# PSUM banks and step schedule of the background modulation sums (`Bg`) during the attention phase

A Trainium2 kernel in Tile, reviewed for correctness before it was run.

## The reference

~~~python
import jax, jax.numpy as jnp
from jax import lax
import numpy as np
D_MODEL = 1024
BATCH = 1
SEQ = 512
DEPTH = 2
CHUNK = 64
N_MIXERS = 2
N_SB_LAYERS = (DEPTH + 1) // 2
N_TM_LAYERS = DEPTH // 2
SB_HEADS = 16
SB_HEAD_DIM = D_MODEL // SB_HEADS
SB_QBLOCK = 128
TM_CHUNK = 128
TM_GROUPS = 8
TM_GROUP_DIM = D_MODEL // TM_GROUPS
D_FF = -(-8 * D_MODEL // (3 * 256)) * 256
EPS = 1e-6
kernel_name = "hybrid_stickbreak_tokenmlp_swiglu"
def rms_norm(x, g):
    xf = x.astype(jnp.float32)
    y = xf * lax.rsqrt(jnp.mean(xf * xf, axis=-1, keepdims=True) + EPS)
    return (y * g.astype(jnp.float32)).astype(x.dtype)
def layer_norm(x, g):
    xf = x.astype(jnp.float32)
    mu = jnp.mean(xf, axis=-1, keepdims=True)
    xc = xf - mu
    y = xc * lax.rsqrt(jnp.mean(xc * xc, axis=-1, keepdims=True) + EPS)
    return (y * g.astype(jnp.float32)).astype(x.dtype)
def ada_modulation(c, w, b):
    m = jax.nn.silu(c) @ w + b
    shift, scale, gate = jnp.split(m, 3, axis=-1)
    return shift[:, None, :], scale[:, None, :], gate[:, None, :]
def stick_breaking_attention(q, k, v):
    S = q.shape[2]
    scale = SB_HEAD_DIM ** -0.5
    outs = []
    for qb in range(S // SB_QBLOCK):
        q0 = qb * SB_QBLOCK
        kend = q0 + SB_QBLOCK
        z = jnp.einsum('bhtd,bhsd->bhts', q[:, :, q0:kend], k[:, :, :kend]).astype(jnp.float32) * scale
        t_idx = q0 + jnp.arange(SB_QBLOCK)[:, None]
        s_idx = jnp.arange(kend)[None, :]
        before = s_idx < t_idx
        log_beta = jax.nn.log_sigmoid(z)
        log_1m = jnp.where(before, jax.nn.log_sigmoid(-z), 0.0)
        later = lax.cumsum(log_1m, axis=3, reverse=True) - log_1m
        a = jnp.where(before, jnp.exp(log_beta + later), 0.0)
        outs.append(jnp.einsum('bhts,bhsd->bhtd', a.astype(v.dtype), v[:, :, :kend]))
    return jnp.concatenate(outs, axis=2)
def stick_breaking_mixer(h, w_qkv, w_o):
    B, S, D = h.shape
    qkv = (h @ w_qkv).reshape(B, S, 3, SB_HEADS, SB_HEAD_DIM)
    q = qkv[:, :, 0].transpose(0, 2, 1, 3)
    k = qkv[:, :, 1].transpose(0, 2, 1, 3)
    v = qkv[:, :, 2].transpose(0, 2, 1, 3)
    o = stick_breaking_attention(q, k, v)
    return o.transpose(0, 2, 1, 3).reshape(B, S, D) @ w_o
def token_mixing_mixer(h, w_in, ln_g, w_s, b_s, w_out):
    B, S, D = h.shape
    uv = jax.nn.gelu(h @ w_in)
    u, v = jnp.split(uv, 2, axis=-1)
    v = layer_norm(v, ln_g)
    n = S // TM_CHUNK
    v = v.reshape(B, n, TM_CHUNK, TM_GROUPS, TM_GROUP_DIM)
    pos = jnp.arange(TM_CHUNK)
    chunk_causal = (pos[:, None] // CHUNK) >= (pos[None, :] // CHUNK)
    ws = jnp.where(chunk_causal[None], w_s, 0.0).astype(v.dtype)
    sv = jnp.einsum('gts,bnsgc->bntgc', ws, v) + b_s.T[None, None, :, :, None]
    y = u * sv.reshape(B, S, D)
    return y @ w_out
def swiglu(h, w_gate, w_up, w_down):
    return (jax.nn.silu(h @ w_gate) * (h @ w_up)) @ w_down
def setup_inputs(seed: int = 0) -> dict:
    key = jax.random.key(seed)
    ks = jax.random.split(key, 24)
    D = D_MODEL
    def nrm(k, shape, s):
        return jax.random.normal(k, shape, jnp.float32) * s
    return {
        "x": nrm(ks[0], (BATCH, SEQ, D), 1.0),
        "c": nrm(ks[1], (BATCH, D), 1.0),
        "mix_ada_w": nrm(ks[2], (DEPTH, D, 3 * D), 0.5 * D ** -0.5),
        "mix_ada_b": nrm(ks[3], (DEPTH, 3 * D), 0.02),
        "mix_pre_g": 1.0 + nrm(ks[4], (DEPTH, D), 0.02),
        "mix_post_g": 1.0 + nrm(ks[5], (DEPTH, D), 0.02),
        "sb_w_qkv": nrm(ks[6], (N_SB_LAYERS, D, 3 * D), D ** -0.5),
        "sb_w_o": nrm(ks[7], (N_SB_LAYERS, D, D), D ** -0.5),
        "tm_w_in": nrm(ks[8], (N_TM_LAYERS, D, 2 * D), D ** -0.5),
        "tm_ln_g": 1.0 + nrm(ks[9], (N_TM_LAYERS, D), 0.02),
        "tm_w_s": nrm(ks[10], (N_TM_LAYERS, TM_GROUPS, TM_CHUNK, TM_CHUNK), TM_CHUNK ** -0.5),
        "tm_b_s": 1.0 + nrm(ks[11], (N_TM_LAYERS, TM_GROUPS, TM_CHUNK), 0.02),
        "tm_w_out": nrm(ks[12], (N_TM_LAYERS, D, D), D ** -0.5),
        "ffn_ada_w": nrm(ks[13], (DEPTH, D, 3 * D), 0.5 * D ** -0.5),
        "ffn_ada_b": nrm(ks[14], (DEPTH, 3 * D), 0.02),
        "ffn_pre_g": 1.0 + nrm(ks[15], (DEPTH, D), 0.02),
        "ffn_post_g": 1.0 + nrm(ks[16], (DEPTH, D), 0.02),
        "ffn_w_gate": nrm(ks[17], (DEPTH, D, D_FF), D ** -0.5),
        "ffn_w_up": nrm(ks[18], (DEPTH, D, D_FF), D ** -0.5),
        "ffn_w_down": nrm(ks[19], (DEPTH, D_FF, D), D_FF ** -0.5),
    }
def reference(x, c, mix_ada_w, mix_ada_b, mix_pre_g, mix_post_g, sb_w_qkv, sb_w_o,
              tm_w_in, tm_ln_g, tm_w_s, tm_b_s, tm_w_out, ffn_ada_w, ffn_ada_b,
              ffn_pre_g, ffn_post_g, ffn_w_gate, ffn_w_up, ffn_w_down):
    for i in range(DEPTH):
        shift, scale, gate = ada_modulation(c, mix_ada_w[i], mix_ada_b[i])
        h = rms_norm(x, mix_pre_g[i]) * (1.0 + scale) + shift
        j = i // N_MIXERS
        if i % N_MIXERS == 0:
            y = stick_breaking_mixer(h, sb_w_qkv[j], sb_w_o[j])
        else:
            y = token_mixing_mixer(h, tm_w_in[j], tm_ln_g[j], tm_w_s[j], tm_b_s[j], tm_w_out[j])
        x = x + gate * rms_norm(y, mix_post_g[i])
        shift, scale, gate = ada_modulation(c, ffn_ada_w[i], ffn_ada_b[i])
        h = rms_norm(x, ffn_pre_g[i]) * (1.0 + scale) + shift
        y = swiglu(h, ffn_w_gate[i], ffn_w_up[i], ffn_w_down[i])
        x = x + gate * rms_norm(y, ffn_post_g[i])
    return x
_drawn_inputs = setup_inputs
def setup_inputs(seed=0):
    import zlib
    import numpy as np
    out = dict(_drawn_inputs(seed))
    spreads = {}
    factors = {'mix_pre_g': 5.84,
     'mix_post_g': 6.536,
     'tm_ln_g': 59.49,
     'tm_b_s': 52.241,
     'ffn_pre_g': 5.039,
     'ffn_post_g': 22.288}
    for name, (base, spread) in spreads.items():
        noise = np.random.default_rng([zlib.crc32(name.encode()), seed]).standard_normal(out[name].shape)
        drawn = base * np.exp(spread * noise) if base else spread * noise
        out[name] = __import__('jax').numpy.asarray(drawn.astype(out[name].dtype))
    for name, factor in factors.items():
        out[name] = (out[name] * factor).astype(out[name].dtype)
    return out
~~~

## The kernel before

This version passed the check below.

Parts that the change does not touch are left out, as marked.

~~~python
from contextlib import ExitStack
import numpy as np
import concourse.bass as bass
import concourse.tile as tile
from concourse import mybir
from concourse._compat import with_exitstack
F32 = mybir.dt.float32
F32R = mybir.dt.float32r
AF = mybir.ActivationFunctionType
ALU = mybir.AluOpType
P = 128
T = 512
NT = T // P
D = 1024
KD = D // P
DFF = 2816
KF = DFF // P
NPAIR = 8
EPS = 1e-6
NF = KF // 2
PAIRS = (tuple(range(NF)), (2, 4, 0, 6, 7, 1, 9, 10, 3, 5, 8))
SEVEN = ((2, 4, 6, 7, 9), (2, 4, 6, 7, 9, 10))
NLAST = 3
@with_exitstack
def trunk(ctx: ExitStack, tc: tile.TileContext, A: dict, out: bass.AP):
    nc = tc.nc
    consts = ctx.enter_context(tc.tile_pool(name="consts", bufs=1))
    wraw = ctx.enter_context(tc.tile_pool(name="wraw", bufs=2))
    wpool = ctx.enter_context(tc.tile_pool(name="wpool", bufs=5))
    adas = ctx.enter_context(tc.tile_pool(name="adas", bufs=1))
    npool = ctx.enter_context(tc.tile_pool(name="npool", bufs=2))
    small = ctx.enter_context(tc.tile_pool(name="small", bufs=4))
    s4 = ctx.enter_context(tc.tile_pool(name="s4", bufs=28))
    dram = ctx.enter_context(tc.tile_pool(name="dram", bufs=1, space=bass.MemoryType.DRAM))
    psum = ctx.enter_context(tc.tile_pool(name="psum", bufs=1, space=bass.MemoryType.PSUM))
# ... lines 36 to 41 left out
    def slot(dt, name, a=2, b=512):
        return s4.tile([P, a, b], dt, tag="s4", name=nm(name))
    def bank(name, tag="b"):
        return psum.tile([P, 512], F32, tag=tag, bufs=6 if tag == "b" else 2, name=nm(name))
# ... lines 46 to 62 left out
    def order(b, before):
        tc.add_manual_dep(
# ... lines 65 to 96 left out
    def wload():
# ... lines 98 to 101 left out
        raw = wraw.tile([P, a, b], F32, tag="raw", name=nm("raw"))
# ... lines 103 to 128 left out
    def wtile(a, b):
        turn[0] = (turn[0] + 1) % sum(c for _, c in wpools)
        pool = wpools[0][0] if turn[0] < wpools[0][1] else wpools[1][0]
        return (
            pool.tile([P, a, b], F32R, tag="wh", name=nm("wh")),
            pool.tile([P, a, b], F32R, tag="wl", name=nm("wl")),
        )
    def block_loads(idx):
        x = wraw.tile([P, KD, P], F32, tag="raw", name=nm("rawx"))
        y = fwork["raw"].tile([P, KD, P], F32, tag="raw2", name=nm("rawy"))
# ... lines 139 to 141 left out
    def blocks(xr, yr):
# ... lines 143 to 145 left out
        b21 = [fp.tile([P, 4, P], F32R, tag=f"b21{i}", name=nm("b21")) for i in range(2)]
        split(b21[0][:], b21[1][:], yr[:, 0:4, :])
        f13 = fp.tile([P, KD, P], F32, tag="f13", name=nm("f13"))
# ... lines 149 to 156 left out
        f24 = fp.tile([P, KD, P], F32, tag="f24", bufs=1, name=nm("f24"))
# ... lines 158 to 161 left out
        def half(t, i):
            return lambda k: (t[0][:, 4 * i + k, :], t[1][:, 4 * i + k, :])
        return {
            "B11": half(x, 0), "B22": half(x, 1), "B21": half(b21, 0),
            "T1": half(t13, 0), "T3": half(t13, 1), "T2": half(t24, 0), "T4": half(t24, 1),
        }
    def down_blocks(raw):
        h, l = wtile(4, 256)
        split(h[:, 0:3, :], l[:, 0:3, :], raw[:, 0:3, :])
        f = fwork["pool"].tile([P, 4, 256], F32, tag="f24", bufs=1, name=nm("f"))
# ... lines 172 to 178 left out
        W = {n: (h[:, i, :], l[:, i, :]) for i, n in enumerate(("B11", "B21", "B22"))}
# ... lines 180 to 192 left out
    NH = 3
    NU = 5
# ... lines 195 to 228 left out
    st0 = tc.tile_pool(name="st0", bufs=1)
    stp = st0.__enter__()
    def ada0_raw(b, q):
        nk, n = (4, 256) if b < 2 else (2, 512)
        raw = stp.tile([P, nk, n], F32, tag="ra", bufs=8, name=nm("ada0"))
        load(raw[:], A["ada0s"][b, q] if b < 2 else A["ada0p"][b - 2, q])
        return raw
    cT = consts.tile([P, KD], F32, name="cT")
    load(cT[:], A["c"])
    x0, a0 = [], []
    for tt in range(NT):
# ... lines 240 to 242 left out
        if tt == 0:
            identt = consts.tile([P, P], F32, name="identt")
            load(identt[:], A["consts"][:, 0, :])
            cols = consts.tile([P, 4, KD], F32, name="cols")
# ... lines 247 to 253 left out
    ones_r = consts.tile([P, P], F32R, name="ones")[:]
    epsb = consts.tile([P, 1], F32, name="epsb")
    dve.memset(epsb[:], EPS)
    oneb = consts.tile([P, 2], F32, name="oneb")
# ... lines 258 to 260 left out
    sc = consts.tile([P, KD], F32, name="sc")
# ... lines 262 to 270 left out
    class Bg:
        def __init__(self, *parts, slots=0, lag=None, gap=2):
            self.slots = slots
            self.lag = slots if lag is None else lag
            self.gap = gap
            self.bank = lambda: bank("adaps", "p")
            self.parts = [
                (n, int(s), int(s) + (n != "G"), {"G": 2, "A": 1, "B": 0}[n]) for n, s in parts
            ]
            self.gen = self.run()
        def run(self):
            for name, at, s, part in self.parts:
# ... lines 283 to 287 left out
                for k in range(KD + self.lag):
                    if k < KD:
                        if self.slots:
                            raw = slot(F32, "rawada", 1, D)[:, 0, :]
                        else:
                            raw = fwork["raw"].tile([P, D], F32, tag="raw2", name=nm("rawada"))[:]
# ... lines 294 to 298 left out
            for name, at, s, part in self.parts:
# ... lines 300 to 304 left out
                for b in range(2):
                    c = slice(b * 512, (b + 1) * 512)
                    h = adas.tile([P, 512], F32R, tag="acch", name=nm("acch"))
                    l = adas.tile([P, 512], F32R, tag="accl", name=nm("accl"))
                    split(h[:], l[:], acc[:, c])
                    for _ in range(self.gap):
                        yield
                    ps = self.bank()
                    mm(ps[:], ones_r, h[:], True, False, last_tp[0])
                    mm(ps[:], ones_r, l[:], False, True)
# ... lines 315 to 320 left out
        def step(self, n=1):
            while n and next(self.gen, self) is not self:
                n -= 1
            return n
    def rms(part, first=None):
        bias = epsb
        if first is not None:
            bias = small.tile([P, 1], F32, tag="ss", name=nm("ss"))
            dve.tensor_scalar(bias[:], first, 1.0 / D, EPS, ALU.mult, ALU.add)
        sd = small.tile([P, 1], F32, tag="sd", name=nm("sd"))
        last_sqrt[0] = act.activation(sd[:], part, AF.Sqrt, bias=bias[:], scale=1.0 / D)
        r = small.tile([P, 1], F32, tag="r", name=nm("r"))
# ... lines 333 to 344 left out
    def boundary(s, tt, y, xin, hT, S, tag):
        halves = [slice(0, 512), slice(512, D)]
        sq = [small.tile([P, 1], F32, tag=f"sq{hf}", name=nm("sq")) for hf in range(2)]
        t = npool.tile([P, D], F32, tag="n", name=nm("t"))
# ... lines 349 to 356 left out
        xd[tt] = dram.tile([P, D], F32, tag=f"x{tt}", bufs=2, name=nm("xd"))
        nc.gpsimd.dma_start(out=xd[tt][:], in_=x)
        sx = small.tile([P, 1], F32, tag="sx", name=nm("sx"))
# ... lines 360 to 365 left out
        for q in range(2):
            ps = bank("tp", tag)
            for k in range(4):
                kk = q * 4 + k
# ... lines 370 to 380 left out
            late.append(a)
        return lambda: sums(S, tt, late)
    def sums(S, tt, a):
        if S is None or tt < 2:
# ... lines 385 to 389 left out
        f, g = [npool.tile([P, 2, 4, P], F32, tag="n", name=nm("fs")) for _ in range(2)]
# ... lines 391 to 402 left out
    def x_load(tt):
        t = slot(F32, "x", 1, D)[:, 0, :]
        load(t, xd[tt][:] if tt in xd else A["x"][tt * P : (tt + 1) * P, :])
        return t
    def out_proj(s, nk, get_act, wkey, J, bg, hT, nxt=(), pre=None, S=None, steps=0, bg2=None):
        last = 0 if steps else 3
        mid = min(nk - J, -(-8 * len(bg.parts) // steps) + 1) if steps else None
        yp = None
        y = [[None, None] for _ in range(NT)]
        def step(k, tt, a, w, halves=(0, 1)):
            for hf in halves:
                if k == 0 or k == mid and tt == last:
                    y[tt][hf] = bank("y", "p" if tt == last else "b")
                mm3(
                    y[tt][hf][:],
# ... lines 418 to 427 left out
        for k in range(nk - J):
            a = get_act(k)
            w = pre["w"][k] if k < npre else wget(wkey(k))
            for tt in range(NT):
                if k >= npre or tt not in pre["y"]:
                    step(k, tt, a, w)
            bg.step(steps)
            if bg2 is not None and mid is not None and k >= mid:
                bg2.step(1)
            if k + 1 == mid:
                yp = slot(F32, "yp")
                for hf in range(2):
                    act.activation(yp[:, hf, :], y[last][hf][:], AF.Copy)
                bg.step(99)
        bg.step(99)
        tail = [
            (k, get_act(k), wget(wkey(k), J + 1 if k == nk - J else 0))
# ... lines 445 to 473 left out
    def sqrt_table():
        with tc.issue_after(last_act[0].ins):
            nc.scalar.preload_act_table_set("sqrt_and_others")
    bg0, bg = Bg("G0", slots=3, gap=1), Bg("A0", "B0", lag=1, gap=1)
    def ada_step(n=1):
        bg.step(bg0.step(n))
    add = consts.tile([P, KD, 2], F32, name="add")
    dve.tensor_copy(add[:, :, 1], cols[:, 1, :])
    dve.tensor_scalar(add[:, :, 0], cols[:, 0, :], 1.0, None, ALU.add)
    mul = consts.tile([P, KD, 2], F32, name="mul")
# ... lines 484 to 486 left out
    def norm0(tt):
        xt = x0[tt]
        junk = npool.tile([P, D], F32, tag="n", name=nm("junk"))
        sx = small.tile([P, 1], F32, tag="sx", name=nm("sx"))
# ... lines 491 to 494 left out
    def turn0(tt):
        xt = x0[tt]
        for q in range(2):
            ps = bank("tp0")
            for k in range(4):
                kk = q * 4 + k
# ... lines 501 to 509 left out
    U = [[slot(F32R, "U", 4, 256) for _ in range(NT)] for _ in range(2)]
# ... lines 511 to 520 left out
    TURNS = (2, 3, 0, 1)
# ... lines 522 to 536 left out
    def ada0_sum(raws, n, nk, tag="acch"):
        acc = adas.tile([P, 512], F32, tag=tag, name=nm("acc"))
# ... lines 539 to 543 left out
    def cols0(k):
        ps = bank("ab0", "p")
        mm(ps[:, 0:4], ident, add[:, k : k + 2, :].rearrange("p n a -> p (n a)"), True, False)
        return ps
    def sums0(ps, acc, k):
        for i in range(4):
            mm(ps[:, i : i + 1], acc[:, i * P : (i + 1) * P], onec, False, i == 3)
        ab = small.tile([P, 2, 2], F32, tag="ab", name=nm("ab"))
# ... lines 552 to 555 left out
    def row0(raws):
        ps = bank("ab0", "p")
        for q, raw in enumerate(raws):
            for k in range(4):
                mm(ps[0:1, :256], sc[:, q * 4 + k : q * 4 + k + 1], raw[:, k, :], q + k == 0, q * 4 + k == 7)
        row = stp.tile([P, 256], F32, tag="row", bufs=2, name=nm("row"))
        dve.tensor_copy(row[0:1, :], ps[0:1, :256])
        ps = bank("ab0", "p")
        for i in range(2):
            mm(ps[:, i : i + 1], row[0:1, i * P : (i + 1) * P], oneb[0:1, 0:1], True, True)
        return ps
    def scales(ps, k):
        ab = small.tile([P, 2, 2], F32, tag="ab", name=nm("ab"))
# ... lines 569 to 594 left out
    wqk0.append(wget(("wqk", 0, 0), 0))
    vb = [bank("v0") for _ in range(NT)]
    pq0, pk0 = bank("pq"), bank("pk")
    v_step(vb, 0, 0, wv0[0])
    h0(scales(ab1, 1), 0, 1)
    wqk0.append(wget(("wqk", 0, 1), 0))
    wload()
    acc = ada0_sum(a2, 512, 2)
    for b in range(1, 4):
        ps = cols0(2 * b)
        if b > 1:
            v_step(vb, 0, 2 * b - 2, wv0[b - 1])
        qk0_step(2 * b - 2)
        an = [ada0_raw(b + 2, q) for q in range(4)] if b < 3 else []
        if b == 1:
            v_step(vb, 0, 1, wv0[0])
        ab = sums0(ps, acc, 2 * b)
        h0(ab, 0, 2 * b)
        wv0.append(wget(("wv", 0, b), 0))
        h0(ab, 1, 2 * b + 1)
        if b < 3:
            wload()
            acc = ada0_sum(an, 512, 2, ("acch", "accl")[b % 2])
        if b > 1:
            v_step(vb, 0, 2 * b - 1, wv0[b - 1])
        if b == 2:
            bg0.step(3)
        qk0_step(2 * b - 1)
        if b == 3:
            bg0.step(1)
    for k in (6, 7):
        v_step(vb, 0, k, wv0[3])
        bg0.step(1)
        qk0_step(k)
        bg0.step(1)
    cc = stp.tile([P, P], F32, name="cc")
    load(cc[:], A["consts"][:, 2, :])
    act.activation(ones_r, cc[:], AF.Copy)
    st0.__exit__(None, None, None)
    fwork["raw"] = ctx.enter_context(tc.tile_pool(name="wraw2", bufs=2))
    vf0 = v_evac(vb, lambda: slot(F32, "vf"))
    vs0 = [slot(F32, "vs") for _ in range(2)]
    vs0 = {tt: shifted(vf0, tt, vs0[tt // 2][:, tt % 2, :]) for tt in TURNS}
    o8 = []
    with tc.tile_pool(name="att", bufs=1) as att, tc.tile_pool(name="att2", bufs=2) as att2:
        qk = {}
        def evac_q(i, pq):
            q = slot(F32R, "q")
            act.activation(q[:, 0, :], pq[:], AF.Copy, scale=0.125)
            dve.scalar_tensor_tensor(
                q[:, 1, :], pq[:], 0.125, q[:, 0, :].bitcast(F32), ALU.mult, ALU.subtract
            )
            qk[i] = [q]
        def evac_k(i, pk):
            kt = slot(F32R, "k")
            split(kt[:, 0, :], kt[:, 1, :], pk[:])
            qk[i].append(kt)
        early = {"y": {3: [None, None], 2: [None, None]}, "w": []}
        def filler():
            for i in range(1, NPAIR):
                for e, evac in enumerate((evac_q, evac_k)):
                    pb = bank("pqk", "p")
                    w = wget(("wqk", i, e))
                    for k in range(KD):
                        h, l = hTk(hT, k, 0, T)
                        mm3(pb[:], w[0][:, k, :], w[1][:, k, :], h, l, k == 0, k == KD - 1)
                        if k == KD - 1:
                            evac(i, pb)
                        yield
            early["w"].extend(wget(("wo", k)) for k in range(NEARLY))
            for tt, y in early["y"].items():
                tok = slice(tt * P, (tt + 1) * P)
                for k, w in enumerate(early["w"]):
                    for hf in range(2):
                        if k == 0:
                            y[hf] = bank("y", "p" if tt == 3 else "b")
                        c = slice(hf * 512, (hf + 1) * 512)
                        mm3(
                            y[hf][:], o8[k][:, 0, tok], o8[k][:, 1, tok],
                            w[0][:, 0, c], w[1][:, 0, c], k == 0, False,
                        )
                        yield
        NEARLY = 4
        FIRST = (8, 9)
        FILLS = (2, 3, 2, 2, 2, 2, 3)
        LAST = (2, 2, 2, 2, 2, 1, 1), (1, 2, 1, 1, 1, 1, 1), (2, 0, 2, 0, 2, 2, 0)
        fgen = filler()
        def fill(n, at=None):
            for j in range(n):
                next(fgen, None)
                if at is not None and j in [min(a, n - 1) for a in at]:
                    ada_step()
        B31, B2, B0 = (3, 1), (2,), (0,)
        gaps = {}
        for js in (B31, B2, B0):
            at, n = {}, 0
            for h in range(2):
                for j in js:
                    at[h, j] = n
                    n += T - P * j + 1
            t = att.tile([P, -(-n // 16) * 16], F32, name=nm("ones"))[:, : n - 1]
            nc.gpsimd.memset(t, 0.0)
            for o in at.values():
                if o:
                    nc.gpsimd.memset(t[:, o - 1 : o], 1.0)
                load(t[:, o : o + P], A["consts"][:, 1, :])
            gaps[js] = t, at, n - 1
        g = att.tile([P, 1040], F32, name="ga")
        nc.gpsimd.memset(g[:], 0.0)
        left = {True: [att.tile([P, 1040], F32, name=nm("left")) for _ in range(3)],
                False: [att.tile([P, 528], F32, name=nm("left"))]}
        def attend(i):
            weights, fs = {}, []
            vhf = i // 4
            def layout(js):
                offs, N = {}, 0
                for j in js:
                    offs[j] = N
                    N += T - P * j
                return offs, N
            def scores(js):
                q, kt = qk[i]
                offs, N = layout(js)
                for j in js:
                    o, n = offs[j], T - P * j
                    js_ = slice(j * P, (j + 1) * P)
                    for t, (a, b) in enumerate(((0, 0), (0, 1), (1, 0))):
                        for h in range(2):
                            hr = slice(64 * h, 64 * h + 64)
                            mm(
                                zb[h][:, o : o + n], q[hr, a, js_], kt[hr, b, j * P : T],
                                j == js[0] and t == 0, t == 2,
                            )
                tri, at, M = gaps[js]
                free = left[js[0] != 2]
                r = free.pop(0)
                free.append(r)
                with tc.issue_after(table.ins):
                    for h in range(2):
                        for j in js:
                            o, n = at[h, j], T - P * j
                            last_act[0] = act.activation(
                                g[:, o : o + n], zb[h][:, offs[j] : offs[j] + n], AF.Sigmoid, scale=-1.0
                            )
                dve.tensor_tensor_scan(r[:, :M], g[:, :M], tri, 1.0, ALU.mult, ALU.max)
                for h in range(2):
                    for j in js:
                        weights[h, j] = r, at[h, j]
            turned = {}
            def flip(blocks, h):
                ps = tw[h]
                n = 0
                for jj, js in blocks:
                    for j in js:
                        r, o = weights[h, j]
                        o += (jj - j) * P
                        transpose(ps[:, n : n + P], r[:, o : o + P])
                        n += P
                ar = att2.tile([P, 2, T], F32R, tag="ar", name=nm("ar"))
                act.activation(ar[:, 0, :n], ps[:, :n], AF.Identity, bias=minus)
                dve.scalar_tensor_tensor(
                    ar[:, 1, :n], ps[:, :n], 1.0, ar[:, 0, :n].bitcast(F32),
                    ALU.subtract, ALU.subtract,
                )
                turned[blocks[0][0], h] = ar
            def values(blocks, h, stop):
                ar = turned[blocks[0][0], h]
                start = blocks is LATE
                n = 0
                for jj, js in blocks:
                    w = len(js) * P
                    for e in range(2):
                        mm(
                            av[h][:, js[0] * P : js[0] * P + w],
                            U[vhf][jj][:, i % 4, h * P : (h + 1) * P], ar[:, e, n : n + w],
                            start and n + e == 0, stop and jj == 3 and e == 1,
                        )
                    n += w
            def gather():
                f = slot(F32, "of", 1, 512)[:, 0, :]
                fs.append(f)
                for h in range(2):
                    main, cross = [slice(64 * e, 64 * e + 64) for e in (h, 1 - h)]
                    act.activation(f[main, :], av[h][cross, :], AF.Copy)
                for h in range(2):
                    main = slice(64 * h, 64 * h + 64)
                    dve.tensor_tensor(f[main, :], av[h][main, :], f[main, :], ALU.add)
            def part():
                o = slot(F32R, "o")
                o8.append(o)
                split(o[:, 0, :], o[:, 1, :], fs[0])
            return scores, flip, values, gather, part
        with tc.issue_after(last_sqrt[0].ins):
            table = nc.scalar.preload_act_table_set("sigmoid_and_others")
        pe["chain"] = True
        evac_q(0, pq0)
        evac_k(0, pk0)
        LATE = ((2, (2,)), (3, (2, 3)))
        EARLY = ((0, (0,)), (1, (0, 1))), ((2, (0, 1)), (3, (0, 1)))
        vb = [bank("v1") for _ in range(NT)]
        zb = [bank("z") for _ in range(2)]
        bg0.bank = bg.bank = lambda: zb[0]
        cur = attend(0)
        for k in range(KD):
            if k % 2 == 0:
                wv = wget(("wv", 1, k // 2))
            v_step(vb, 1, k, wv)
            if k in (3, 5):
                cur[0](B31 if k == 3 else B2)
            if k in (1, 2, 6):
                ada_step()
            if k > 3:
                tt = TURNS[k - 4]
                u_step(vf0, 0, tt, vs0[tt])
        vf1 = v_evac(vb, lambda: npool.tile([P, 2, 512], F32, tag="n", name=nm("vf")))
        def shifted1(n):
            vs = att.tile([P, 512], F32, tag="vs", name=nm("vs"))
            return shifted(vf1, TURNS[n], vs[:])
        vs1 = shifted1(0)
        dve.chain = True
        tw = [bank("tw") for _ in range(2)]
        av = [bank("av") for _ in range(2)]
        fill(3, (1,))
        cur[0](B0)
        for n in FIRST:
            fill(n, (0, 2, 4, 6))
        for i in range(NPAIR):
            scores, flip, values, gather, part = cur
            more = i + 1 < NPAIR
            F = iter(FILLS if i < 5 else LAST[i - 5])
            flip(LATE, 0)
            flip(LATE, 1)
            if i:
                last_part()
            fill(next(F))
            if more:
                cur = attend(i + 1)
                cur[0](B31)
            fill(next(F), (1,))
            values(LATE, 0, False)
            values(LATE, 1, False)
            fill(next(F))
            flip(EARLY[0], 0)
            flip(EARLY[0], 1)
            if i < 4:
                u_step(vf1, 1, TURNS[i], vs1)
                vs1 = shifted1(i + 1) if i < 3 else None
            fill(next(F))
            if more:
                cur[0](B2)
            fill(next(F), (1,))
            values(EARLY[0], 0, False)
            values(EARLY[0], 1, False)
            flip(EARLY[1], 0)
            flip(EARLY[1], 1)
            fill(next(F))
            if more:
                cur[0](B0)
            fill(next(F), (1,) if i > 3 else ())
            values(EARLY[1], 0, True)
            values(EARLY[1], 1, True)
            gather()
            last_part = part
        last_part()
        for _ in fgen:
            pass
        ada_step(99)
        pe["chain"] = dve.chain = False
    wpool2 = ctx.enter_context(tc.tile_pool(name="wpool2", bufs=1))
    wpools.append((wpool2, 1))
    def act_split(src):
        t = slot(F32R, "as")
        split(t[:, 0, :], t[:, 1, :], src)
        return t[:, 0, :], t[:, 1, :]
    jpool = ctx.enter_context(tc.tile_pool(name="jpool", bufs=1))
    junk = jpool.tile([P, D], F32, name="junk")
    fpool = ctx.enter_context(tc.tile_pool(name="fpool", bufs=2))
    fwork["pool"] = fpool
    class Ffn:
        def __init__(self, s, li, hT, S):
            self.s, self.li, self.hT, self.S = s, li, hT, S
            self.act = []
            self.ws = {}
        def w(self, f, look):
            if f not in self.ws:
                self.ws[f] = [wget(("wgu", self.li, f, e), look) for e in range(2)]
            return self.ws[f]
        def unit(self, f, lo, n, look=3):
            w = self.w(f, look)
            g = bank("gu")
            gp, up = g[:, :n], g[:, n:]
            for pb, ww in ((gp, w[0]), (up, w[1])):
                for k in range(KD):
                    h, l = hB(self.hT, k, lo, n)
                    mm3(pb, ww[0][:, k, :], ww[1][:, k, :], h, l, k == 0, k == KD - 1)
            def evac():
                if f // 2 == len(self.act):
                    self.act.append(slot(F32, "act"))
                st = fpool.tile([P, 768], F32, tag="e", name=nm("silu"))
                last_act[0] = act.activation(st[:, :n], gp, AF.Silu)
                dve.tensor_tensor(
                    self.act[f // 2][:, f % 2, lo : lo + n], st[:, :n], up, ALU.mult
                )
            return evac
        def first(self):
            return [lambda f=f: self.unit(f, 0, 256, 2) for f in range(NH)]
        def seven(self, f):
            W = wget(("blocks", (self.li, f - NH)), 1)
            R1, R2, R3 = [bank(n)[:, :256] for n in ("r1", "r2", "r3")]
            S = {n: (lambda k, t=self.S[n]: (t[0][:, k, :], t[1][:, k, :])) for n in "1234"}
            S["A11"] = lambda k: hB(self.hT, k, 0, 256)
            S["A12"] = lambda k: hB(self.hT, k + 4, 0, 256)
            S["A22"] = lambda k: hB(self.hT, k + 4, 256, 256)
            def product(o, a, b, start, stop):
                for k in range(4):
                    h, l = S[a](k)
                    wh, wl = W[b](k)
                    mm3(o, wh, wl, h, l, start and k == 0, stop and k == 3)
            e = fpool.tile([P, 3, 256], F32, tag="e", name=nm("e"))
            gu = npool.tile([P, 2, T], F32, tag="n", name=nm("gu"))
            lo, hi = slice(0, 256), slice(256, T)
            s1, u1, s5 = [e[:, i, :] for i in range(3)]
            product(R1, "A11", "B11", True, False)
            act.activation(s1, R1, AF.Copy)
            product(R2, "A12", "B21", True, True)
            dve.tensor_tensor(gu[:, 0, lo], R2, s1, ALU.add)
            product(R3, "1", "T1", True, False)
            act.activation(s5, R3, AF.Copy)
            product(R1, "2", "T2", False, False)
            act.activation(u1, R1, AF.Copy)
            product(R3, "4", "B22", False, True)
            dve.tensor_tensor(gu[:, 1, lo], R3, u1, ALU.subtract)
            product(R1, "3", "T3", False, False)
            dve.tensor_tensor(gu[:, 1, hi], s5, R1, ALU.subtract)
            def rest():
                product(R1, "A22", "T4", False, True)
                act.activation(gu[:, 0, lo], gu[:, 0, lo], AF.Silu)
                last_act[0] = act.activation(gu[:, 0, hi], R1, AF.Silu)
                if f // 2 == len(self.act):
                    self.act.append(slot(F32, "act"))
                dve.tensor_tensor(
                    self.act[f // 2][:, f % 2, :], gu[:, 0, :], gu[:, 1, :], ALU.mult
                )
            return rest
        def units(self, bg0):
            for f in range(NH):
                self.unit(f, 256, 256)()
            for f in range(NH, KF):
                self.seven(f)()
                if f % 3:
                    bg0.step(1)
            bg0.step(99)
        def run(self, bg0, bg, bg2, steps, nhT, nxt, nS=None):
            self.units(bg0)
            out_proj(
                self.s, KF, lambda k: act_split(self.act[k // 2][:, k % 2, :]),
                lambda k: ("wdown", k), 4, bg, nhT, nxt, None, nS, steps, bg2,
            )
        def last(self, bg0):
            self.units(bg0)
            G = ada["G", 3].rearrange("p (h q c) -> p h q c", h=2, q=2)
            kept = {}
            def operands(q, p):
                a = self.act[p]
                t = slot(F32R, "ah"), slot(F32R, "al")
                split(t[0][:], t[1][:], a[:])
                def A(e, c):
                    return lambda s: [
                        u[:, c, s * 256 + e * P : s * 256 + e * P + P] for u in t
                    ]
                ops = {f"A{e + 1}{c + 1}": A(e, c) for e in range(2) for c in range(2)}
                if p not in SEVEN[q]:
                    return ops
                if p not in kept:
                    f = slot(F32, "S", 4, 256)
                    kept[p] = f
                    v = a[:].rearrange("p c (s e t) -> p c s e t", s=2, e=2)
                    S1, S2, S3, S4 = [
                        f[:, i, :].rearrange("p (s t) -> p s t", s=2) for i in range(4)
                    ]
                    dve.tensor_tensor(S1, v[:, 0, :, 1, :], v[:, 1, :, 1, :], ALU.add)
                    dve.tensor_tensor(S2, S1, v[:, 0, :, 0, :], ALU.subtract)
                    dve.tensor_tensor(S3, v[:, 0, :, 1, :], v[:, 0, :, 0, :], ALU.subtract)
                    dve.tensor_tensor(S4, v[:, 1, :, 0, :], S2, ALU.subtract)
                f = kept[p]
                g = slot(F32R, "Sh", 4, 256), slot(F32R, "Sl", 4, 256)
                split(g[0][:], g[1][:], f[:])
                def S(i):
                    return lambda s: [u[:, i, s * P : (s + 1) * P] for u in g]
                ops.update({f"S{i + 1}": S(i) for i in range(4)})
                return ops
            def eight(p, O, W, banks, s, es, start):
                w = [[t[:, 2 * c : 2 * c + 2, :] for t in W] for c in range(2)]
                for e in es:
                    for c in range(2):
                        h, l = O[f"A{e + 1}{c + 1}"](s)
                        o = banks["XY"[e], s][:].rearrange("p (h c) -> p h c", h=2)
                        mm3(o, h, l, w[c][0], w[c][1], start and c == 0, False)
            SUMS = (
                ("Z", 0, "A11", "B11"), ("W", 0, "S1", "T1"), ("Z", 1, "S2", "T2"),
                ("W", 1, "S3", "T3"), ("X", 0, "A12", "B21"), ("X", 1, "S4", "B22"),
                ("Y", 0, "A22", "T4"),
            )
            def seven(O, W, banks, fresh):
                for n, i, a, b in SUMS:
                    for s in range(2):
                        h, l = O[a](s)
                        mm3(
                            banks[n, s][:, i * 256 : (i + 1) * 256], h, l, *W[b],
                            (n, s) in fresh, False,
                        )
                        fresh.discard((n, s))
            def common(banks):
                us = []
                for s in range(2):
                    u = fpool.tile([P, 4, 256], F32, tag="f13", name=nm("u"))
                    z = [banks["Z", s][:, i * 256 : (i + 1) * 256] for i in range(2)]
                    w = [banks["W", s][:, i * 256 : (i + 1) * 256] for i in range(2)]
                    act.activation(u[:, 0, :], z[0], AF.Copy)
                    dve.tensor_tensor(u[:, 3, :], z[1], u[:, 0, :], ALU.add)
                    dve.tensor_tensor(u[:, 1, :], w[0], u[:, 3, :], ALU.add)
# ... lines 1016 to 1019 left out
            def whole(us, banks, tt, q):
# ... lines 1021 to 1024 left out
                sq = small.tile([P, 1], F32, tag=f"sq{q}{tt}", bufs=1, name=nm("sq"))
# ... lines 1026 to 1032 left out
            O = operands(0, PAIRS[0][0])
            for q in range(2):
                banks = {(n, s): bank(n, "p" if n == "W" else "b") for n in "ZWXY" for s in range(2)}
                fresh = set(banks)
                tail = []
                us = None
                for n, p in enumerate(PAIRS[q]):
                    W = wget(("wdn", q, p), 2)
                    now = O
                    if n + 1 < NF or q == 0:
                        O = operands(*((q, PAIRS[q][n + 1]) if n + 1 < NF else (1, PAIRS[1][0])))
# ... lines 1044 to 1077 left out
    def u_unit(hT, m, lo, n, w):
        ub = bank("u")
        for k in range(KD):
            for c in range(0, n, 256):
# ... lines 1082 to 1094 left out
    STEPS = 2
    def u_first(hT, ms):
        ev = []
        for m in ms:
            uw[m] = wget(("win_u", m), 1)
            ev.append(u_unit(hT, m, 0, 256, uw[m]))
        return lambda: [e() for e in ev]
    def gmlp(bg, hT, nhT, nS, nxt):
        wsr = wraw.tile([P, KD, P], F32, tag="raw", name="wsr")
# ... lines 1104 to 1117 left out
        def v_gelu(vb, tt, hf):
            act.activation(
                vt[tt][:, 0, hf * 512 : (hf + 1) * 512], vb[tt][:], AF.Gelu_apprx_tanh
            )
        vb = [bank("v") for _ in range(NT)]
        for k in range(KD):
            if k % 2 == 0:
                wv = wget(("win_v", 0, k // 2))
            for tt in range(NT):
                v_mm(vb, tt, k, wv)
            bg.step(STEPS)
        for tt in range(NT):
            v_gelu(vb, tt, 0)
        vb = [bank("v") for _ in range(NT)]
        for k in range(4):
            if k % 2 == 0:
                wv = wget(("win_v", 1, k // 2))
            for tt in range(NT):
                v_mm(vb, tt, k, wv)
            bg.step(STEPS)
        bg.step(99)
        tail = [wget(("win_v", 1, j)) for j in (2, 3)]
        st = small.tile([P, NT, 2, 6], F32, tag="bns", bufs=1, name=nm("bns"))
        mv = small.tile([P, NT, 2], F32, tag="mv", bufs=1, name=nm("mv"))
# ... lines 1142 to 1148 left out
        sd = small.tile([P, 28], F32, tag="sd4", bufs=1, name=nm("sd4"))[:, :NT]
        act.activation(sd, mv[:, :, 1], AF.Sqrt, bias=epsb[:])
        r = small.tile([P, NT], F32, tag="r4", bufs=1, name=nm("r4"))
# ... lines 1152 to 1159 left out
        def mix(m):
            um = u4[m // 2][:, m % 2, :]
            sv = bank("sv")
            for n in range(NT):
                mm3(
# ... lines 1165 to 1168 left out
            t = fpool.tile([P, 768], F32, tag="e", name=nm("svt"))[:, :T]
# ... lines 1170 to 1179 left out
        def part(k):
            w = wget(("wout", k), 2)
            pre["w"].append(w)
            for tt, y in pre["y"].items():
                for hf in range(2):
                    if k == 0:
                        y[hf] = bank("y", "p" if tt == 3 else "b")
                    c = slice(hf * 512, (hf + 1) * 512)
                    tok = slice(tt * P, (tt + 1) * P)
# ... lines 1189 to 1197 left out
        out_proj(
            2, KD, lambda k: sp[k], lambda k: ("wout", k), 4, bg, nhT, nxt, pre, nS,
        )
    hT1, hT2, hT3 = {}, {}, {}
    S1, S3 = {}, {}
    f0, f1 = Ffn(1, 0, hT1, S1), Ffn(3, 1, hT3, S3)
    out_proj(
        0, KD, lambda k: (o8[k][:, 0, :], o8[k][:, 1, :]), lambda k: ("wo", k),
        4, bg, hT1, f0.first(), early, S1,
    )
    bg2 = Bg("A2", "B2", lag=1, gap=3)
    f0.run(
        Bg("G1", slots=1), Bg("A1", "B1", "G2"), bg2, 2, hT2,
        [lambda a=a: u_first(hT2, range(a, min(a + 2, NU))) for a in range(0, NU, 2)],
    )
    gmlp(bg2, hT2, hT3, S3, f1.first())
# ... lines 1214 to 1286 left out
def kernel(**inputs):
# ... lines 1288 to 1292 left out
    for k, v in _layout(i).items():
        arrays["in_" + k] = v
        aps[k] = nc.dram_tensor("in_" + k, v.shape, mybir.dt.from_np(v.dtype), kind="ExternalInput").ap()
    out = nc.dram_tensor("out_0", (T, D), F32, kind="ExternalOutput").ap()
# ... lines 1297 to 1301 left out
~~~

## The change

The background job `bg0`, which produces the first gate row `G0`, used to borrow the score bank `zb[0]` for its summing matmuls. It now borrows the two `av` banks, which stay idle until the first `values` call, so the score banks stay free for `scores`. Since `G0` then has only a few steps left, the two `FIRST` fills call the background job twice each instead of four times, which thins its work ahead of the pair loop. `bg` (`A0`, `B0`) still borrows `zb[0]`.

~~~diff
--- before.py
+++ after.py
@@ -792,9 +792,9 @@
         LATE = ((2, (2,)), (3, (2, 3)))
         EARLY = ((0, (0,)), (1, (0, 1))), ((2, (0, 1)), (3, (0, 1)))
         vb = [bank("v1") for _ in range(NT)]
         zb = [bank("z") for _ in range(2)]
-        bg0.bank = bg.bank = lambda: zb[0]
+        bg.bank = lambda: zb[0]
         cur = attend(0)
         for k in range(KD):
             if k % 2 == 0:
                 wv = wget(("wv", 1, k // 2))
@@ -813,12 +813,14 @@
         vs1 = shifted1(0)
         dve.chain = True
         tw = [bank("tw") for _ in range(2)]
         av = [bank("av") for _ in range(2)]
+        turn_av = iter(av)
+        bg0.bank = lambda: next(turn_av)
         fill(3, (1,))
         cur[0](B0)
         for n in FIRST:
-            fill(n, (0, 2, 4, 6))
+            fill(n, (2, 6))
         for i in range(NPAIR):
             scores, flip, values, gather, part = cur
             more = i + 1 < NPAIR
             F = iter(FILLS if i < 5 else LAST[i - 5])
~~~

## The check

The check is the build for the chip, then a run in the instruction-level simulator with its race detector on. The run must end, and the outputs must be finite and agree with the reference within bounds. The ways it can end:

A. it passes
B. a data race: two accesses to the same memory (SBUF, PSUM or DRAM) that nothing orders, a PSUM bank conflict among them
C. a semaphore race: a wait that different increments can meet, or an increment or clear that is not ordered with a wait and can change what the wait sees
D. deadlock or hang: instructions wait on each other for ever, whether the build finds the cycle, the simulator stops, or the run times out
E. NaN or inf turns up in an output or on the way
F. wrong values: finite, but they differ from the reference by more than the check allows
G. a read of memory that was never written or still holds another tile's data, or an access out of bounds
H. the build refuses the kernel: no space, an operand or instruction that the hardware rules do not allow, or a check of the builder such as low-precision accumulation
I. the chip stops the program with an error

## The review, before the run

**`bg0` in the `av` banks.** `G0` is one part, and `for b in range(2)` asks for two banks, so `next(turn_av)` is called twice and the iterator suffices. The hidden load loop appears to yield once per `k` of `range(KD + self.lag)`, which is 8 + 3 = 11 steps. Steps before the attention pool are 3 + 1 + 4 = 8. The `k in (1, 2, 6)` calls bring 11 and `fill(3, (1,))` brings 12, which is the split and the gap. The bank calls are steps 13 and 14, both inside `fill(8, (2, 6))`. They come after `bg0.bank` is set and before `values(LATE, 0, False)`. A yield after each bank would move the second call to step 15, still early enough.

**PSUM bits in `av`.** The `G0` matmuls start and stop a full-bank group. `values` with `blocks is LATE` starts again, which clears the bits. Columns 0:256 are then overwritten by the first `EARLY` matmuls that write them. Tile orders the evacuation against those writes. Safe.

**Slots for `av` and `tw`.** First writes in tag "b" now come in the order `av`, then `tw`. All four take slots of the `v1` banks, which `v_evac` has already read. Safe.

**Shapes, dtypes, numerics.** Both banks are [P, 512] F32 and the arithmetic is unchanged. Safe.

**Step budget of `bg`.** This deserves the least trust. `bg.step(bg0.step(n))` gives `bg` only what `bg0` leaves, and the edit removes four calls.
- `bg0` consumes 11 + 2 gap yields = 13 steps.
- `bg` has two parts with `lag=1`, so 2 × 9 = 18 load steps. Four bank rounds with `gap=1` follow. Its bank calls fall on its own steps 20 to 23, which are overall steps 33, 34, 35 and 36.
- Before the edit: 12 + 8 from `FIRST` = 20. Pairs 0 to 3 add 8 and pairs 4 to 6 add 9, giving 37 by the end of pair 6. All four bank calls (up to 36) fit.
- After the edit: 12 + 4 = 16, then 24, then 33 by the end of pair 6. Only the first bank call is done. Pair 7 has fills `(2, 0, 2, 0, 2, 2, 0)`, so its only step is number 34, in the fifth fill. Steps 35 and 36 happen in `ada_step(99)`.

**Who needs `zb[0]` by then.** The filler yields 7 × 2 × 8 = 112 times for q and k, then 8 for `tt` 3 and 8 for `tt` 2. Fills through pair 6 total 20 + 80 + 12 + 8 = 120. The first `fill(2)` of pair 7 therefore runs items 121 and 122, which first write the two `bank("y", ... "b")` tiles of `tt` 2.

Tag "b" has six slots: `zb` ×2, `tw` ×2, `av` ×2. `tw` and `av` are still needed by the later flips and `values` of pair 7. The two y tiles must therefore take both `zb` slots. `zb[1]` is finished after the last scores, but `zb[0]` is not released until the bank matmuls of steps 34 to 36 and their readers are done.

Those matmuls are traced after the y matmuls, and `pe["chain"] = True` holds until after `ada_step(99)`. If that flag orders PE work as written, the second y tile waits for `zb[0]`, while the matmul that finishes with `zb[0]` waits behind y. DVE is chained too, so the late splits cannot move ahead either. That is a slot cycle.

**What could rescue it.** The hidden load loop might yield less than once per `k`. Then `bg0` would ask for banks before `turn_av` exists, which does not fit this edit. The priming `bg0.step(3)` with three slots also fits one yield per `k`. A softer chain would rescue it too.

**Chances.** A 0.17, B 0.01, C 0.01, D 0.75, E 0.01, F 0.02, G 0.01, H 0.02, I 0.00.

Forecast: D

## The result

The version deadlocked.

~~~text
DeadlockException: Deadlock detected!
Tile wh_315_2065 (needed by I-2067, InstActivation from kernel.py::126) is waiting for a slot of tag 'wh' of pool 'wpool' (bufs=5); all of that tag's slots are held by wh_274_1744, wh_284_1832, wh_295_1934, wh_309_2053, wh_312_2059.
Tile raw_351_2385 (needed by I-2386, InstDMACopy from kernel.py::83) is waiting for a slot of tag 'raw' of pool 'wraw' (bufs=2); all of that tag's slots are held by raw_314_2063, raw_317_2069.
Tile rawy_451_2826 (needed by I-2828, InstDMACopy from kernel.py::83) is waiting for a slot of tag 'raw2' of pool 'wraw2' (bufs=2); all of that tag's slots are held by rawy_437_2797, rawy_439_2801.
Tile y_336_2224 (needed by I-2225, InstMatmult from kernel.py::70) is waiting for a slot of tag 'b' of pool 'psum' (bufs=6); all of that tag's slots are held by av_161_834, av_162_835, tw_159_832, tw_160_833, y_335_2220, z_132_640.
Tile acch_339_2263 (needed by I-2265, InstActivation from kernel.py::88) is waiting for a slot of tag 'acch' of pool 'adas' (bufs=1); all of that tag's slots are held by acch_329_2188.
If the tiles on a line above must be live at the same time, raise bufs= for their tag or give some of them another tag.
  line 1299, in kernel: with tile.TileContext(nc) as tc:
~~~

## The repair

A later version passed the same check. Against the failing version:

~~~diff
--- before.py
+++ after.py
@@ -796,19 +796,21 @@
         bg.bank = lambda: zb[0]
         cur = attend(0)
         for k in range(KD):
             if k % 2 == 0:
                 wv = wget(("wv", 1, k // 2))
             v_step(vb, 1, k, wv)
             if k in (3, 5):
                 cur[0](B31 if k == 3 else B2)
             if k in (1, 2, 6):
-                ada_step()
+                bg0.step(1)
+            elif k in (0, 4, 7):
+                bg.step(1)
             if k > 3:
                 tt = TURNS[k - 4]
                 u_step(vf0, 0, tt, vs0[tt])
         vf1 = v_evac(vb, lambda: npool.tile([P, 2, 512], F32, tag="n", name=nm("vf")))
         def shifted1(n):
             vs = att.tile([P, 512], F32, tag="vs", name=nm("vs"))
             return shifted(vf1, TURNS[n], vs[:])
         vs1 = shifted1(0)
         dve.chain = True
@@ -846,19 +848,19 @@
                 cur[0](B2)
             fill(next(F), (1,))
             values(EARLY[0], 0, False)
             values(EARLY[0], 1, False)
             flip(EARLY[1], 0)
             flip(EARLY[1], 1)
             fill(next(F))
             if more:
                 cur[0](B0)
-            fill(next(F), (1,) if i > 3 else ())
+            fill(next(F), (1,) if i > 3 or i == 0 else ())
             values(EARLY[1], 0, True)
             values(EARLY[1], 1, True)
             gather()
             last_part = part
         last_part()
         for _ in fgen:
             pass
         ada_step(99)
         pe["chain"] = dve.chain = False
~~~

## Which parts matter

Each of these was run through the same check:

- only the part of the repair at lines 805 to 805 (from `ada_step()`) of the failing version: passed the check
- only the part of the repair at lines 855 to 855 (from `fill(next(F), (1,) if i > 3 else ())`) of the failing version: deadlocked, as before

## Why

**The fault.** The edit to `fill(n, (2, 6))` removes four calls of `ada_step` and leaves `bg`, which still borrows `zb[0]`, short of steps. Its last uses of `zb[0]` are now traced after the `tt` 2 y tiles, the second of which needs that slot.

**Steps needed.** From the printed lines, and assuming one yield per load trip, `bg0` takes 8 + 3 load yields and 2 gap yields, 13 in all. `bg` takes 2 × 9 load yields. Its four bank calls then fall on its own steps 20 to 23. Since `bg.step(bg0.step(n))` gives `bg` only what `bg0` leaves, these are overall steps 33 to 36.

**Steps given.**
- The printed calls before the pool give 8, the v loop gives 3, and `fill(3, (1,))` gives 1.
- The `FIRST` fills give 8 before the edit and 4 after it.
- Pairs 0 to 3 give 2 each and pairs 4 to 6 give 3 each, 17 together.
- By the end of pair 6 that is 37 before the edit and 33 after it.
- Pair 7, with fills `(2, 0, 2, 0, 2, 2, 0)`, gives one step, in its fifth fill. The rest runs in `ada_step(99)`.

**Waiter and holder.** The fills through pair 6 take 20 + 80 + 12 + 8 = 120 filler items: 112 for q and k, and 8 for `tt` 3. The first `fill(2)` of pair 7 runs items 121 and 122, which first write the two `tt` 2 tiles of tag "b". These fit `y_335_2220` and `y_336_2224`.

Tag "b" then holds two `av`, two `tw`, the first y tile and one z tile. `zb[1]` has no use after the last scores, so the z tile should be `zb[0]`. In code order the y tile comes first. The remaining bank matmuls into `zb[0]` follow in pair 7's fifth fill and in `ada_step(99)`.

So the y tile waits for a slot whose last users stand later in the code, and those users do not run ahead of it. `tw` and `av` cannot help, because the flips and `values` calls later in pair 7 still use them.

The message agrees on the `Bg` side. `acch_329_2188` was split before the y tiles and is still held, which fits its matmul not having run. `acch_339_2263` comes after them and waits for that single slot.

**The repair.** The part at line 805 alone passed. It calls `bg0.step(1)` on the old three trips and `bg.step(1)` on trips 0, 4 and 7. That adds three steps, so 36 are done by the end of pair 6. The last bank call then lands in pair 6's seventh fill, before the y tiles. This cures the trace order, but with no step to spare.

The part at line 855 adds one step in pair 0. Alone it reaches 34 by the end of pair 6, leaving steps 35 and 36 too late, and it deadlocked as before. With both parts the count is 37.

**What is not to blame.** The repaired version keeps `turn_av` and `(2, 6)`, so moving `bg0` to the `av` banks did no harm there. Restoring `(0, 2, 4, 6)` would also give 37 (not run).

**Not settled.** The edge that keeps the late matmuls behind the y matmul is not printed. `pe["chain"] = True` is the likely source, but its code is left out. The `wh`, `raw` and `raw2` lines look like knock-on waits; the message does not prove that for each.

## On a chip

The build stops with `DeadlockException`, so no program reaches the chip. If the same order were forced by hand, the waits could not be met; the Trainium skill's page "Debugging Trainium Hangs" names an unsatisfiable set of dependencies as a cause of hangs. No run on a chip is shown.

## The review in hindsight

The review was right in its letter and in its cause. The deciding step was counting three things on one axis: the bank calls at steps "33, 34, 35 and 36", the 33 steps given by the end of pair 6, and filler items 121 and 122 as the first writes of the `tt` 2 y tiles. It then named the six holders of tag "b" and which one could not be released. The message lists that set with the first y tile in place of one z tile, as the review's account of the second y tile implies, and the runs of the two repair parts fit the same count.

One reason is not the one the message shows. The review said "DVE is chained too, so the late splits cannot move ahead either." The message shows an activation in the late round waiting for tag `acch`. That pool was printed with `bufs=1`, so the single slot was enough to hold the split back.

## What to carry to other kernels

When background work is stepped from a foreground schedule, removing a few step calls can delay whatever is queued behind them. Count the steps needed up to the last use of each borrowed bank, and the steps given before the next tile that needs its slot. Here the versions with 33 and 34 deadlocked and the one with 36 passed the check. Do the count for the second job in the queue as well, not only for the job whose schedule was edited.
